# A change to a kernel

A Trainium2 kernel in raw Bass. Each change is traced through the code before it is run; then its result is given, and at the end why.

## The inputs

From the reference program:

~~~python
D_MODEL = 1024
BATCH = 1
SEQ = 512
DEPTH = 1
D_SSM = 512
SSM_GROUP = 16
N_SSM_GROUPS = D_SSM // SSM_GROUP
SSM_STATE = 64
D_ATTN = 512
HEAD_DIM = 64
N_HEADS = D_ATTN // HEAD_DIM
D_MIX = D_SSM + D_ATTN
D_IN = D_SSM + 3 * D_ATTN
MOBA_BLOCK = 256
MOBA_TOPK = 3
Q_CHUNK = 32
N_BUCKETS = 32
MAX_DISTANCE = 128
N_MEM = 256
X_HEADS = 4
X_HEAD_DIM = 128
D_X = X_HEADS * X_HEAD_DIM
D_FF = 2816
CONV_W = 3
EPS = 1e-6
NEG = -1e30
kernel_name = 'hybrid_s5_moba_memxattn_convffn'
~~~

The reference program's inputs, by name, type and shape:

~~~text
x: float32 [1, 512, 1024]
mem: float32 [1, 256, 1024]
norm_mix: float32 [1, 1024]
w_in: float32 [1, 1024, 2048]
attn_qn: float32 [1, 64]
attn_kn: float32 [1, 64]
ssm_lam_re: float32 [1, 32, 64]
ssm_lam_im: float32 [1, 32, 64]
ssm_log_step: float32 [1, 32]
ssm_b_re: float32 [1, 32, 64, 16]
ssm_b_im: float32 [1, 32, 64, 16]
ssm_c_re: float32 [1, 32, 16, 64]
ssm_c_im: float32 [1, 32, 16, 64]
ssm_d: float32 [1, 512]
ssm_w_glu: float32 [1, 512, 512]
ssm_b_glu: float32 [1, 512]
gnorm_ssm: float32 [1, 512]
gnorm_attn: float32 [1, 512]
w_out: float32 [1, 1024, 1024]
rel_bias: float32 [32, 8]
norm_xattn: float32 [1, 1024]
norm_mem: float32 [1, 1024]
x_wq: float32 [1, 1024, 512]
x_wkv: float32 [1, 1024, 1024]
x_wo: float32 [1, 512, 1024]
x_qn: float32 [1, 128]
x_kn: float32 [1, 128]
norm_ffn: float32 [1, 1024]
ffn_w_up: float32 [1, 1024, 5632]
ffn_conv_w: float32 [1, 3, 1, 5632]
ffn_conv_b: float32 [1, 5632]
ffn_w_down: float32 [1, 2816, 1024]
~~~

## The kernel

This version passes the check below. Parts that the changes do not touch are left out, as marked.

~~~python
import math
from contextlib import ExitStack
import numpy as np
import concourse.bass as bass
from concourse import mybir
T = 512
TT = T // 128
D = 1024
KD = D // 128
DS = 512
G, CG, NS = 32, 16, 64
GP = G // 2
H, HD = 8, 64
M = 256
MT = M // 128
XH, XD = 4, 128
DF = 2816
FT = DF // 128
EPS = 1e-6
NEG = -1e30
NB, MAXD = 32, 128
L = 8
NC = T // L
QG = 8
NQ = G // QG
QP = QG // 2
GAINS = [("norm_xattn", 8), ("norm_mem", 8), ("norm_ffn", 8), ("gnorm_ssm", 4),
         ("gnorm_attn", 4), ("ssm_d", 4), ("ssm_b_glu", 4), ("x_qn", 1), ("x_kn", 1),
         ("attn_qn", 1), ("attn_kn", 1)]
N_GAIN = len(GAINS) + 2
COL = {}
_at = 0
for _n, _k in GAINS:
    COL[_n] = _at
    _at += _k
NG = _at
U_SSM, U_Q, U_K, U_V, U_MK, U_MV = 0, 4, 8, 12, 16, 20
# ... lines 38 to 51 stand in the diff
TURN2 = round((2 * math.pi - TURN1) * 2 ** 22) / 2 ** 22
TURN3 = 2 * math.pi - TURN1 - TURN2
TOP = 3.141592
def bucket_table():
    t = np.zeros((NB + 1, 384), np.float32)
    half = NB // 2
    for y in range(384):
        dist = 255 - y
        if dist < 0:
            t[NB, y] = 1.0
            continue
        b = dist
        if dist >= half:
            b = min(half + int(math.log(dist / half) / math.log(MAXD / half) * (NB - half)), NB - 1)
        t[b, y] += 1.0
        t[NB - 1, y] -= 1.0
    return t
def layer(nc, A, out):
    f32, f32r = mybir.dt.float32, mybir.dt.float32r
    ALU, ACT, AX = mybir.AluOpType, mybir.ActivationFunctionType, mybir.AxisListType
    scr_u = nc.dram_tensor("scr_u", (DS, L, NC), f32).ap()
    scr_y = nc.dram_tensor("scr_y", (NQ, 128, QG, NC), f32).ap()
    scr_t = nc.dram_tensor("scr_t", (H * 384,), f32).ap()
    scr_b = nc.dram_tensor("scr_b", (128 * H * 384,), f32).ap()
    ctx = ExitStack()
    with ctx:
        def sb(name, shape, dt=f32):
            return ctx.enter_context(nc.sbuf_tensor(name, shape, dt))
        def sem(name):
            return ctx.enter_context(nc.semaphore(name))
        wring = sb("wring", [128, 4, 2, 1024], f32r)
        xs = sb("xs", [128, 2, KD, T], f32r)
        bs = sb("bs", [128, 2, 2048], f32r)
        raw = sb("raw", [128, 2, 2048])
        ident = sb("ident", [128, 128])
        ones = sb("ones", [128, 1])
# ... lines 88 to 130 left out
        mkrow = region(R0 + 4096, MT, 512)
# ... lines 132 to 137 left out
        uT = region(R1, NQ, T)
        xv = region(R1, MT, 512)
        yT = region(R0 + 5376, NQ, T)
# ... lines 141 to 159 left out
        memr = mrow.rearrange("p (t d) -> p t d", t=MT)
        ccol_flat = ccol[:, :, :].rearrange("p a b -> p (a b)")
        pb = [ctx.enter_context(nc.psum_tensor(f"pb{i}", [128, 512], f32)) for i in range(8)]
# ... lines 163 to 170 left out
        t_in = [sem(f"t_in{q}") for q in range(NQ)]
        sy_out = [sem(f"sy_out{q}") for q in range(NQ)]
        y_in = [sem(f"y_in{q}") for q in range(NQ)]
# ... lines 174 to 194 left out
        w1p_ready, ca_ready = sem("w1p_ready"), sem("ca_ready")
        ab_ready, pw_ready = sem("ab_ready"), sem("pw_ready")
        mem_ready, zz_ready = sem("mem_ready"), sem("zz_ready")
        gelu_ready, glu_in, hb_ready = sem("gelu_ready"), sem("glu_in"), sem("hb_ready")
        y2_ready, ysq_ready, ysum_ready = sem("y2_ready"), sem("ysq_ready"), sem("ysum_ready")
        ym_ready = sem("ym_ready")
        logit_ready, pv_done = sem("logit_ready"), sem("pv_done")
        rl_ready, rlrow_ready, ya_ready = sem("rl_ready"), sem("rlrow_ready"), sem("ya_ready")
        yasq_ready, yasum_ready = sem("yasq_ready"), sem("yasum_ready")
        conv_ready, gate_ready = sem("conv_ready"), sem("gate_ready")
        hff_ready, res_ready = sem("hff_ready"), sem("res_ready")
        XO_BANK, W_BANK = (0, 2, 1, 7), (0, 1, 2, 0, 3, 1, 2, 3)
        uses, fills = {}, [0] * 8
        def use(bank, name):
            uses[name] = (bank, fills[bank])
            fills[bank] += 1
        def plan():
            use(4, "nmix"); use(5, "lam")
            for b in range(4):
                use(b, f"xa{b}")
            for b in range(4):
                use(4 + b, f"xc{b}")
            use(6, "cr"); use(7, "cm"); use(4, "xb"); use(5, "par"); use(6, "relb")
            for m in range(4):
                use(m, f"u{m}")
            def four(pre):
                for i in range(4):
                    use(6 + i % 2, f"{pre}{i}")
            for p in "qkv":
                for t in range(TT):
                    use(t, f"{p}{t}")
            for q in range(NQ):
                use(4, f"w1r{q}"); use(5, f"w1i{q}"); use(6, f"ka{q}"); use(7, f"kb{q}")
                use(4, f"vr{q}"); use(5, f"vi{q}")
                if q > 0:
# ... lines 230 to 238 stand in the diff
            use(0, "mk0"); use(1, "mk1"); use(0, "mv0"); use(1, "mv1")
            use(2, "z0"); use(0, "z1"); use(1, "z2"); use(2, "z3")
            use(5, "kx0"); use(3, "kx1")
            for t in range(TT):
                for half in range(2):
                    use((2 * t + half) % 3, f"g{t}{half}")
            for t in range(TT):
                for half in range(2):
                    use((2 * t + half + 2) % 4, f"o{t}{half}")
                    use(4 + (2 * t + half) % 4, f"x2{t}{half}")
            for t in range(TT):
                use(t % 3, f"qx{t}"); use(min(t, 2), f"qxt{t}")
            for s in range(TT * XH):
                use(3 + s % 3, f"xs{s}"); use(6, f"xp{s}")
            for t in range(TT):
                use(7, f"xpv{t}"); use(XO_BANK[t], f"xo{t}")
                for half in range(2):
                    use(W_BANK[2 * t + half], f"w{t}{half}")
            for t in range(TT):
                for half in range(2):
                    use(4 + (2 * t + half) % 4, f"x3{t}{half}")
            for j in range(2 * FT):
                use(j % 4, f"f{j}")
            for b in range(8):
                use(b, f"d{b}")
        plan()
        DONE = {m: f"u{m}" for m in range(4)}
        DONE.update({U_Q + 3: "q3", U_K + 3: "k3", U_V + 3: "v3", U_MK + 3: "mk1", U_MV + 3: "mv1",
                     U_GLU: "z1", U_GLU + 1: "z3", U_OUT + 2: "g30", U_OUT + 3: "g31",
                     U_OA + 2: "o30", U_OA + 3: "o31", U_XQ + 3: "qx3", U_XO + 1: "w30", U_XO + 3: "w31"})
        DONE.update({U_UP + j: f"f{j}" for j in range(2 * FT)})
        def wait_unit(eng, u, r=0):
            if u in DONE:
                bank, n = uses[DONE[u]]
                eng.wait_ge(bank_full[bank], r + (n + 1))
            else:
                eng.wait_ge(unit_used, r * 4 + sum(v not in DONE for v in range(u + 1)))
        def fill(pe, name, r=0):
            bank, n = uses[name]
            if n > 0:
                pe.wait_ge(bank_free[bank], r + n)
            return pb[bank]
        def filled(ins, name):
            ins.then_inc(bank_full[uses[name][0]], 1)
        def read(eng, name, r=0):
            bank, n = uses[name]
            eng.wait_ge(bank_full[bank], r + (n + 1))
            return pb[bank]
        def drained(ins, name):
            ins.then_inc(bank_free[uses[name][0]], 1)
        def after_drain(eng, name, r=0):
            bank, n = uses[name]
            eng.wait_ge(bank_free[bank], r + (n + 1))
        X_DONE = TT * (H // 2 - 1)
        def pt_evac(eng, copy, s):
            if s >= 4:
                pair = s // 2 - 2
                if pair % 4 == 3:
                    read(eng, f"pv{pair // 4}")
                else:
                    eng.wait_ge(pv_done, pair + 1 - pair // 4)
            n = (s // H + 1) * 128
            p = read(eng, f"pt{s}")
            ins = copy(ptb[:, s % 4, 0:n], p[:, 0:n])
            if s != SS_AT:
                drained(ins, f"pt{s}")
            return p
# ... lines 306 to 373 left out
        def unit_gain(u):
            if U_OA <= u < U_XQ:
                return COL["gnorm_attn"] + 2 * ((u - U_OA) // 2)
# ... lines 377 to 379 left out
        def split_hi(act, u, r=0):
            if u == 0:
                act.wait_ge(first_in, 16)
            else:
                act.wait_ge(raw_in[u // 2 % 2], r * 16 + 16 * (u // 4 + 1))
            if u >= 4:
                wait_unit(act, u - 4, r)
            g = unit_gain(u)
            if g is None:
                ins = nc.scalar.activation(w_unit(u, 0), raw_unit(u), ACT.Copy)
            else:
                for k in range(2):
                    ins = nc.scalar.activation(w_unit(u, 0)[:, k, :], raw_unit(u)[:, k, :], ACT.Copy,
                                               scale=gcol[:, g + k:g + k + 1])
            ins.then_inc(hi_done, 1)
        def split_lo(dve, u, r=0):
            dve.wait_ge(hi_done, r * 4 + (u + 1))
            g = unit_gain(u)
            if g is None:
                ins = nc.vector.tensor_tensor(w_unit(u, 1), raw_unit(u), w_unit(u, 0).bitcast(f32), ALU.subtract)
            else:
                for k in range(2):
                    ins = nc.vector.scalar_tensor_tensor(
                        out=w_unit(u, 1)[:, k, :], in0=raw_unit(u)[:, k, :], scalar=gcol[:, g + k:g + k + 1],
                        in1=w_unit(u, 0)[:, k, :].bitcast(f32), op0=ALU.mult, op1=ALU.subtract)
            ins.then_inc(lo_done, 1)
# ... lines 406 to 414 left out
        EV = [("x", TT, D), ("mem", MT, D), ("q", TT * H, HD), ("k", TT * H, HD), ("mk", MT * XH, XD),
# ... lines 416 to 444 left out
        def _(sync):
# ... lines 446 to 474 left out
            for t in range(MT):
# ... lines 476 to 514 left out
            for q in range(1, NQ):
# ... lines 516 to 519 left out
            sync.wait_ge(su_out, 16 * (NQ - 1))
            u_read(slice(QG, G), u_in)
            sync.wait_ge(tab_out, 16)
            for q in range(NQ - 1):
# ... lines 524 to 528 left out
            after_drain(sync, f"vi{NQ - 1}")
# ... lines 530 to 535 left out
            y_back(NQ - 1)
            load_chunk(sync, 13)
            sync.wait_ge(zz_ready, NQ)
# ... lines 539 to 559 left out
        def _(pool):
# ... lines 561 to 684 left out
            def glu_input(q):
                pool.wait_ge(gelu_ready, q + 1)
                link(nc.gpsimd.tensor_copy(xs[:, 0, 4 + q, :], yT[:, q, :]))
                nc.gpsimd.tensor_tensor(xs[:, 1, 4 + q, :], yT[:, q, :], xs[:, 0, 4 + q, :].bitcast(f32), ALU.subtract)\
                    .then_inc(glu_in, 1)
# ... lines 690 to 693 left out
            pow_event(EVN["mk"])
# ... lines 695 to 722 left out
        def _(act):
# ... lines 724 to 745 left out
            split_hi(act, 0)
# ... lines 747 to 751 left out
            split_hi(act, 1)
# ... lines 753 to 760 left out
            split_hi(act, 2)
            split_hi(act, 3)
# ... lines 763 to 765 left out
            split_hi(act, U_Q)
# ... lines 767 to 775 left out
            act.wait_ge(mem_in, 16 * MT)
            for t in range(MT):
                row_square(act, "mem", t, memr[:, t, :])
            drained(A_(xbc, read(act, "xb")[:, :], ACT.Copy), "xb")
            split_hi(act, U_Q + 1)
# ... lines 781 to 833 left out
            split_hi(act, 6)
            weights_in(0)
            load_chunk(act, 4)
            split_hi(act, 7)
# ... lines 838 to 842 left out
            split_hi(act, 8)
            split_hi(act, 9)
            after_drain(act, "u3")
            rows("q", qk)
            split_hi(act, 10)
            inv_root("q")
            split_hi(act, 11)
# ... lines 850 to 853 left out
            split_hi(act, 12)
# ... lines 855 to 857 left out
            split_hi(act, 13)
# ... lines 859 to 861 left out
            split_hi(act, 14)
# ... lines 863 to 866 left out
            split_hi(act, 15)
            load_chunk(act, 8)
            split_hi(act, 16)
            for i in range(4):
                m_hi(i)
            split_hi(act, 17)
# ... lines 873 to 875 left out
            split_hi(act, 18)
            rows("v", vrow, (0,))
            kernels_in(3)
            for t in range(1, TT):
                rows("v", vrow, (t,))
                kt_evac(t - 1)
            split_hi(act, 19)
            kt_evac(TT - 1)
            load_chunk(act, 10)
            split_hi(act, 20)
            for q in range(3):
                gelu(q)
            split_hi(act, 21)
            def mem_rows(name, dst, t):
                c = EVC["mem"] + t
                drained(A_(dst[:, t, :], read(act, f"{name}{t}")[:, :], ACT.Copy, scale=rs[:, c:c + 1]), f"{name}{t}")
            def tile_hi(name, dst):
                A_(dst, read(act, name)[:, :].rearrange("p (a n) -> p a n", a=4), ACT.Copy).then_inc(act_hi, 1)
            def ya_square(t):
                act.wait_ge(ym_ready, 4)
                after_drain(act, f"pv{t}")
                if t >= 1:
                    act.wait_ge(yasum_ready, t)
                A_(yasq[:, :, :].rearrange("p a n -> p (a n)"), yrow[:, t, :], ACT.Square).then_inc(yasq_ready, 1)
            def ya_hi(t):
                after_drain(act, f"pv{t}")
                A_(xs[:, 0, 4:8, t * 128:(t + 1) * 128], yrow[:, t, :].rearrange("p (a n) -> p a n", a=4), ACT.Copy)\
                    .then_inc(act_hi, 1)
            def factors_in(t):
                drained(A_(yrow[:, t, :], read(act, f"rl{t}")[:, :], ACT.Copy), f"rl{t}")
            def kx_in(i):
                drained(A_(kxT[:, 2 * i:2 * i + 2, :].rearrange("p h m -> p (h m)"), read(act, f"kx{i}")[:, :],
                           ACT.Copy, scale=gcol[:, COL["x_kn"]:COL["x_kn"] + 1]), f"kx{i}")
            def probabilities(s):
                n = (s // H + 1) * 128
                if s >= 4:
                    read(act, f"pt{s - 4}")
                p = read(act, f"sc{s}")
# ... lines 914 to 939 stand in the diff
                if s in YA_AT:
# ... lines 941 to 954 stand in the diff
            ya_square(TT - 1)
            def x_hi(name, t):
                for half in range(2):
                    tile_hi(f"{name}{t}{half}", xs[:, 0, 4 * half:4 * half + 4, t * 128:(t + 1) * 128])
            def h_square(name, last_add, event, i, t):
                after_drain(act, f"{last_add}{t}1")
                row_square(act, event, i, hres[:, t, :])
            for t in range(TT):
                if t == TT - 1:
                    split_hi(act, U_XQ)
                    split_hi(act, U_XQ + 1)
                    split_hi(act, U_XQ + 2)
                h_square("x2", "o", "x2", t, t)
                if t >= 1:
                    x_hi("x2", t - 1)
            split_hi(act, U_XQ + 3)
            x_hi("x2", TT - 1)
            act.wait_ge(x2r_ready, 1)
            def qx_rows(t):
                c = EVC["x2"] + t
                drained(A_(qk[:, t, :], read(act, f"qx{t}")[:, :], ACT.Copy, scale=rs[:, c:c + 1]), f"qx{t}")
            def xo_hi(t):
                tile_hi(f"xo{t}", bs[:, 0, :].rearrange("p (a n) -> p a n", a=4)[:, :, t * 128:(t + 1) * 128])
            qx_rows(0)
            qx_rows(1)
            def x_probabilities(s):
                if s >= 2:
                    read(act, f"xp{s - 2}")
                p = read(act, f"xs{s}")
                act.wait_ge(logit_ready, TT * H + s + 1)
                drained(A_(pbuf[:, s % 2, 0:M], p[:, 0:M], ACT.Exp, bias=nmx[:, 32 + s:33 + s],
                           accum_out=lsum[:, 32 + s:33 + s]), f"xs{s}")
            x_probabilities(0)
            for s in range(TT * XH):
                if s % 2 == 1:
# ... lines 990 to 996 left out
                if s in XO_AT:
                    split_hi(act, U_XO + XO_AT.index(s))
# ... lines 999 to 1003 left out
            split_hi(act, U_UP)
            x_hi("x3", 1)
            h_square("x3", "w", "x32", 0, 2)
            split_hi(act, U_UP + 1)
            split_hi(act, U_UP + 2)
            h_square("x3", "w", "x33", 0, 3)
            split_hi(act, U_UP + 3)
            x_hi("x3", 2)
            x_hi("x3", 3)
            def up_round(i, first=False, split=None):
                for j in range(4):
# ... lines 1015 to 1019 left out
                    split_next(act, split_hi, i, j)
# ... lines 1021 to 1035 left out
            with act.Fori(0, FT // 4 - 1) as r:
                for n in range(4, 8):
                    split_hi(act, U_DOWN + n, r)
                    down_hi(n, r)
            for n in range(FT // 4 * 4, FT):
                split_hi(act, U_DOWN + n)
                down_hi(n)
        @block.vector
        def _(dve):
# ... lines 1045 to 1049 left out
            V = nc.vector
            def tt(o, a, b, op):
                return V.tensor_tensor(o, a, b, op)
            def ts(o, a, s1, s2, o1, o2):
                return V.tensor_scalar(o, a, s1, s2, o1, o2)
            def stt(o, a, s1, b, o1, o2):
                return V.scalar_tensor_tensor(out=o, in0=a, scalar=s1, in1=b, op0=o1, op1=o2)
# ... lines 1057 to 1078 left out
            def head_event(name, src, tiles, heads, pre, last=True):
                for t in tiles:
# ... lines 1081 to 1084 left out
                    else:
                        sqr = qk[:, 3, :] if name == "mk" else sqr_late
                        link(tt(sqr, src[:, t, :], src[:, t, :], ALU.mult))
                    c = EVC[name] + at * heads
                    link(V.reduce_sum(sq[:, c:c + heads], sqr.rearrange("p (h n) -> p h n", h=heads), AX.X))
# ... lines 1090 to 1098 left out
            V.memset(ones[:, :], 1.0).then_inc(ones_ok, 1)
            V.memset(quart[:, :], math.pi / 2)
            dve.wait_ge(ones_ok, 1)
            one = ones[:, 0:1].to_broadcast([128, NC])
            V.tensor_tensor_scan(kidx[:, :], one, one, -1.0, ALU.mult, ALU.add)
            V.memset(relb[NB:NB + 1, :], NEG).then_inc(relb_ok, 1)
            p = read(dve, "nmix")
            drained(V.tensor_copy(nmix[:, :], p[:, 0:KD]), "nmix")
# ... lines 1107 to 1118 left out
            def turn_step():
                link(V.tensor_scalar_mul(c(19), c(7), L / (2 * math.pi)))
                link(V.tensor_scalar_add(c(20), c(19), MAGIC))
                link(stt(c(20), c(20), MAGIC, c(19), ALU.subtract, ALU.subtract))
                link(V.tensor_scalar_add(c(21), c(20), 96.0))
                link(V.tensor_scalar_sub(c(21), c(21), 96.0))
# ... lines 1125 to 1128 left out
            def turns(step):
# ... lines 1130 to 1132 left out
                if step == 1:
                    link(tt(tc, ta, tb, ALU.add))
                    link(V.tensor_scalar_add(tc, tc, MAGIC))
# ... lines 1136 to 1143 left out
            V.tensor_copy(prow[:, 2, :].rearrange("p (b n) -> p b n", b=2),
                          lsrow[:, :].unsqueeze(2).to_broadcast([GP, 2, NS])).then_inc(step_row, 1)
            split_lo(dve, 0)
            p = read(dve, "lam")
            drained(V.tensor_copy(lam[:, :], p[:, 0:3 * GP]), "lam")
            after_drain(dve, "lam")
            V.tensor_scalar_min(c(11), lam[:, 0:GP], -1e-4).then_inc(lre_ready, 1)
            x_half_lo(0, LOW)
            x_half_lo(0, HIGH)
            split_lo(dve, 1)
# ... lines 1154 to 1158 left out
            V.reciprocal(c(12), c(12)).then_inc(den_ready, 1)
            x_half_lo(1, HIGH)
            split_lo(dve, 2)
# ... lines 1162 to 1180 left out
            split_lo(dve, 3)
# ... lines 1182 to 1184 left out
            split_lo(dve, U_Q)
            dve.wait_ge(sq_done, TT + MT)
# ... lines 1187 to 1196 left out
            split_lo(dve, 5)
            u_evac(3)
            turns(2)
            split_lo(dve, 6)
            turns(3)
            split_lo(dve, 7)
            def m_lo(i):
                p = read(dve, f"m{i}")
                dve.wait_ge(act_hi, n_hi[0] + 2)
                for j in range(2):
                    cc = COL["norm_mem"] + 2 * i + j
                    at = slice(i * 512 + j * M, i * 512 + (j + 1) * M)
                    ins = lo_of(p[:, j * M:(j + 1) * M], bs[:, 0, at], bs[:, 1, at], gcol[:, cc:cc + 1])
                drained(ins, f"m{i}")
            def scan(q):
# ... lines 1212 to 1228 left out
                for g in range(QP):
                    decay = sp[:, 6, q * QP + g:q * QP + g + 1].to_broadcast([128, NC])
                    V.tensor_tensor_scan(i1[:, g, :], decay, r1[:, g, :], 0.0, ALU.mult, ALU.add)
                    last = V.tensor_tensor_scan(r0[:, g, :], decay, i0[:, g, :], 0.0, ALU.mult, ALU.add)
# ... lines 1233 to 1249 left out
            split_lo(dve, 8)
            split_lo(dve, 9)
            head_event("q", qk, range(TT), H, "q")
            split_lo(dve, 10)
# ... lines 1254 to 1256 left out
            V.tensor_scalar_mul(hbglu[:, :], gcol[:, b:b + 4], 0.5).then_inc(hb_ready, 1)
            split_lo(dve, 11)
            root("mem", mem_ready)
            scan(1)
            split_lo(dve, 12)
            split_lo(dve, 13)
            skip_in(0)
            head_event("k", qk, (0, 1), H, "k", False)
            split_lo(dve, 14)
# ... lines 1266 to 1269 left out
            split_lo(dve, 15)
            split_lo(dve, 16)
            head_rows("k", qk, range(TT), H, HD)
            skip_in(1)
            split_lo(dve, 17)
            split_lo(dve, 18)
            scan(3)
            V.memset(bias[:, :, 0:256], 0.0).then_inc(far_zero, 1)
            split_lo(dve, 19)
            skip_in(2)
            split_lo(dve, 20)
            dve.wait_ge(far_zero, 1)
            dve.wait_ge(bias_in, 16)
            def normalise(bank, l0, heads, width, t):
                p = read(dve, bank)
                link(V.reciprocal(rl[:, 0:heads], lsum[:, l0:l0 + heads]))
                drained(tt(yrow[:, t, :].rearrange("p (h n) -> p h n", h=heads),
                           p[:, :].rearrange("p (h n) -> p h n", h=heads),
                           rl[:, 0:heads].unsqueeze(2).to_broadcast([128, heads, width]), ALU.mult), bank)
                after_drain(dve, bank)
            def tile_lo(name, hi, lo, last=True):
                ins = lo_of(read(dve, name)[:, :].rearrange("p (a n) -> p a n", a=4), hi, lo)
                drained(ins, name)
            def ya_scale(t):
                p = read(dve, f"pv{t}")
                after_drain(dve, f"rl{t}")
                drained(tt(yrow[:, t, :], p[:, :], yrow[:, t, :], ALU.mult), f"pv{t}")
            def ya_lo(t):
                at = slice(t * 128, (t + 1) * 128)
                lo_of(yrow[:, t, :].rearrange("p (a n) -> p a n", a=4), xs[:, 0, 4:8, at], xs[:, 1, 4:8, at])\
                    .then_inc(ya_ready, 1)
            def inverse_sums(t):
                after_drain(dve, f"sc{H * t + H - 1}")
                V.reciprocal(rl[:, H * t:H * t + H], lsum[:, H * t:H * t + H]).then_inc(rl_ready, 1)
            def residual(name, t, half, factor=1.0):
                o = hres[:, t, half * 512:(half + 1) * 512]
                drained(stt(o, read(dve, name)[:, :], factor, o, ALU.mult, ALU.add), name)
            def g_residual(n):
                residual(f"g{n // 2}{n % 2}", n // 2, n % 2, rs[:, EVC["ss"] + n // 2:EVC["ss"] + n // 2 + 1])
            def logits(s):
                h, n = s % H, (s // H + 1) * 128
                p = read(dve, f"sc{s}")
                V.tensor_tensor_reduce(out=p[:, 0:n], in0=p[:, 0:n], in1=bias[:, h, 512 - n:512], scale=-1.0,
# ... lines 1313 to 1328 stand in the diff
                if s > H and s % H == 2:
                    ya_scale(s // H - 1)
                if s == 5:
                    skip_in(3)
                if s in (MK_ROWS_AT, MK_ROWS_AT + 1):
                    t = s - MK_ROWS_AT
# ... lines 1335 to 1351 stand in the diff
                    if at == s:
                        g_residual(n)
                if s - 1 in SPLIT_AT:
                    split_lo(dve, SPLIT_AT[s - 1])
            inverse_sums(TT - 1)
            pt_evac(dve, V.tensor_copy, TT * H - 1)
            split_lo(dve, U_OA + 2)
            ya_scale(TT - 1)
            split_lo(dve, U_OA + 3)
            for n in range(len(G_ADD_AT), 2 * TT):
                g_residual(n)
            ya_lo(TT - 1)
            p = read(dve, "sa")
            drained(V.tensor_copy(ev(sq, "ya"), p[:, 0:TT]), "sa")
            after_drain(dve, "sa")
            mean_sq("ya")
            root("ya")
            def x_lo(name, t):
                for half in range(2):
                    at = (slice(4 * half, 4 * half + 4), slice(t * 128, (t + 1) * 128))
                    tile_lo(f"{name}{t}{half}", xs[:, 0, at[0], at[1]], xs[:, 1, at[0], at[1]])
            for half in range(2):
                for t in range(TT):
                    after_drain(dve, f"g{t}{half}")
            for t in range(TT):
                for half in range(2):
                    c = EVC["ya"] + t
                    if t == TT - 1 and half == 0:
                        split_lo(dve, U_XQ)
                    residual(f"o{t}{half}", t, half, rs[:, c:c + 1])
                if t == TT - 1:
                    split_lo(dve, U_XQ + 1)
                    split_lo(dve, U_XQ + 2)
                if t >= 1:
                    x_lo("x2", t - 1)
            dve.wait_ge(sq_done, TT + MT + TT)
            mean_sq("x2")
            split_lo(dve, U_XQ + 3)
            root("x2", x2r_ready)
            x_lo("x2", TT - 1)
            def qx_event(t):
                head_event(f"qx{t}", qk, [t], XH, "qx")
            def qx_rows(t):
                head_rows(f"qx{t}", qk, [t], XH, XD)
# ... lines 1396 to 1403 left out
            def x3_mean(t):
                dve.wait_ge(sq_done, 2 * TT + MT + t + 1)
# ... lines 1406 to 1417 left out
            def row_max(s):
                p = read(dve, f"xs{s}")
                V.tensor_reduce(nmx[:, 32 + s:33 + s], p[:, 0:M], AX.X, ALU.max, negate=True)\
                    .then_inc(logit_ready, 1)
            row_max(0)
            for s in range(TT * XH):
# ... lines 1424 to 1428 left out
                if s >= 2 and s % 2 == 0:
                    xp_evac(dve, V.tensor_copy, s - 1)
# ... lines 1431 to 1438 left out
                if s - 1 in XO_AT:
                    split_lo(dve, U_XO + XO_AT.index(s - 1))
# ... lines 1441 to 1444 left out
            xp_evac(dve, V.tensor_copy, TT * XH - 1)
# ... lines 1446 to 1453 left out
            split_lo(dve, U_UP)
            x_lo("x3", 1)
            x3_mean(2)
            split_lo(dve, U_UP + 1)
            w_residual(3)
            x3_rows(2)
            split_lo(dve, U_UP + 2)
            x3_mean(3)
            split_lo(dve, U_UP + 3)
# ... lines 1463 to 1466 left out
            def up_round(i):
                for j in range(4):
# ... lines 1469 to 1475 left out
                    split_next(dve, split_lo, i, j)
# ... lines 1477 to 1492 left out
            with dve.Fori(0, FT // 4 - 1) as r:
                for n in range(4, 8):
                    split_lo(dve, U_DOWN + n, r)
                    down_lo(n, r)
            for n in range(FT // 4 * 4, FT):
                split_lo(dve, U_DOWN + n)
# ... lines 1499 to 1504 left out
        def _(pe):
# ... lines 1506 to 1509 left out
            def used(ins, u):
                if u in DONE:
                    filled(ins, DONE[u])
                else:
                    ins.then_inc(unit_used, 1)
            def cols_unit(u, kts, xhi, bank_names, halfway=None):
                pe.wait_ge(lo_done, u + 1)
                wh, wl = w_unit(u, 0), w_unit(u, 1)
                for i, name in enumerate(bank_names):
# ... lines 1519 to 1524 left out
                    filled(last, name)
            def rows_tile(u, u0, units, act_tile, t, tiles, name):
# ... lines 1527 to 1529 left out
                p = fill(pe, name) if j == 0 else pb[uses[name][0]]
# ... lines 1531 to 1534 left out
                if j == units - 1:
                    filled(last, name)
# ... lines 1537 to 1546 left out
            def mk_tile(n):
                rows_tile(U_MK + n // MT, U_MK, 4, m_tile, n % MT, MT, f"mk{n % MT}")
            def mv_tile(n):
                rows_tile(U_MV + n // MT, U_MV, 4, m_tile, n % MT, MT, f"mv{n % MT}")
            pe.wait_ge(ident_ok, 1)
            def x_transposes(t):
                pe.wait_ge(x_in[t], 16)
                half, name = t // 2, f"x{'ac'[t // 2]}"
                for d in range(KD):
                    p = pb[4 * half + d // 2]
# ... lines 1557 to 1560 left out
                    if t % 2 == 1 and d % 2 == 1:
                        filled(last, f"{name}{d // 2}")
            def u_half(u, half):
# ... lines 1564 to 1566 left out
                at, p = slice(half * 256, half * 256 + 256), pb[uses[f"u{u}"][0]]
# ... lines 1568 to 1572 left out
                if half == 1:
                    filled(last, f"u{u}")
            pe.wait_ge(nrow_in, 16)
            p = fill(pe, "nmix")
            filled(tr(p[:, 0:KD], nrow[:, :]), "nmix")
            for i in range(12):
                mm(pb[7][:, 0:128], ident[:, :], ident[:, :])
# ... lines 1580 to 1585 left out
            filled(last, "lam")
# ... lines 1587 to 1593 left out
            def token_factors(name, event):
                p = fill(pe, name)
                for t in range(TT):
                    cc = EVC[event] + t
                    last = mm(p[:, t * 128:(t + 1) * 128], rs[:, cc:cc + 1].to_broadcast([128, 128]), ident[:, :])
                filled(last, name)
            u_unit(2)
            pe.wait_ge(c_in, 16 * 4)
            for i, name in enumerate(("cr", "cm")):
# ... lines 1603 to 1605 left out
                filled(last, name)
# ... lines 1607 to 1615 left out
            filled(tr(p[:, 152:240], crow[:, 1, :]), "par")
# ... lines 1617 to 1619 left out
            filled(mm(p[0:H, 0:384], relb[:, :], qk[0:NB + 1, 3, 0:384]), "relb")
            def m_transposes(i):
                if i == 0:
                    pe.wait_ge(mem_in, 16 * MT)
# ... lines 1624 to 1627 left out
                filled(last, f"m{i}")
            def weights_in(q):
                pe.wait_ge(w1p_ready, q + 1)
                for i, n in enumerate("ri"):
# ... lines 1632 to 1634 left out
                    filled(last, f"w1{n}{q}")
            def kernels_in(q):
                pe.wait_ge(ca_ready, q + 1)
                p = [fill(pe, f"k{n}{q}") for n in "ab"]
                for a in range(QP):
                    at = slice(a * (L + 1) * CG, a * (L + 1) * CG + L * CG)
                    for part in range(2):
                        for b in range(2):
# ... lines 1643 to 1645 left out
                            if a == QP - 1 and part == 1:
                                filled(last, f"k{'ab'[b]}{q}")
            def states_in(q):
# ... lines 1649 to 1651 left out
                for i, n in enumerate("ri"):
# ... lines 1653 to 1658 left out
                    filled(last, f"v{n}{q}")
            def outputs(q, a):
# ... lines 1661 to 1666 left out
                p = [pb[uses[f"y{n}{q}"][0]] for n in "eo"]
# ... lines 1668 to 1671 left out
                for part in range(2):
                    for b in range(2):
# ... lines 1674 to 1676 left out
                        if a == QP - 1 and part == 1:
                            filled(last, f"y{'eo'[b]}{q}")
            def head_transposes(pre, base, src, t):
# ... lines 1680 to 1683 left out
                filled(last, f"{pre}{t}")
# ... lines 1685 to 1730 left out
            def scores(s):
                t, j = s // H, s % H // 2
                p = [fill(pe, f"sc{s + b}") for b in range(2)]
                for a in range(t + 1):
                    for b in range(2):
# ... lines 1736 to 1738 left out
                        if a == t:
                            filled(last, f"sc{s + b}")
            def prob_transposes(pre, sc, s, tiles, ring, last_of_fill=True):
                after_drain(pe, f"{sc}{s}")
                p = fill(pe, f"{pre}{s}")
                for a in range(tiles):
                    last = tr(p[:, a * 128:(a + 1) * 128], pbuf[:, s % ring, a * 128:(a + 1) * 128])
                if last_of_fill:
                    filled(last, f"{pre}{s}")
            def values(s):
                t, j = s // H, s % H // 2
                after_drain(pe, f"pt{s}")
                after_drain(pe, f"pt{s + 1}")
                p = fill(pe, f"pv{t}") if j == 0 else pb[uses[f"pv{t}"][0]]
                for a in range(t + 1):
                    for b in range(2):
                        at = (s % H + b) * HD
                        last = mm(p[b * HD:(b + 1) * HD, j * 128:(j + 1) * 128], vrow[:, a, at:at + HD],
                                  ptb[:, (s + b) % 4, a * 128:(a + 1) * 128], a == 0, a == t)
                if j == H // 2 - 1:
                    filled(last, f"pv{t}")
                else:
                    last.then_inc(pv_done, 1)
            def factors(t):
                pe.wait_ge(rlrow_ready, t + 1)
                p = fill(pe, f"rl{t}")
                for j in range(4):
                    last = tr(p[:, j * 128:(j + 1) * 128], yrow[:, t, j * 128:(j + 1) * 128])
                filled(last, f"rl{t}")
            def x_values(s):
                t, h = s // XH, s % XH
                after_drain(pe, f"xp{s}")
                p = fill(pe, f"xpv{t}") if h == 0 else pb[uses[f"xpv{t}"][0]]
                for a in range(MT):
                    last = mm(p[:, h * XD:(h + 1) * XD], ptb[:, s % 2, a * 128:(a + 1) * 128],
                              xv[:, a, h * XD:(h + 1) * XD], a == 0, a == MT - 1)
                if h == XH - 1:
                    filled(last, f"xpv{t}")
                else:
                    last.then_inc(pv_done, 1)
            NMK = 2 * TT + MT
            def glu_half(m, half):
                u, at = U_GLU + m // 2, slice(m % 2 * 128, m % 2 * 128 + 128)
                pe.wait_ge(lo_done, u + 1)
                p = pb[uses[f"z{m}"][0]] if half else fill(pe, f"z{m}")
                for k in (2 * half, 2 * half + 1):
                    last = mm3(p[:, :], w_unit(u, 0)[:, k, at], w_unit(u, 1)[:, k, at], xs[:, 0, 4 + k, :],
                               xs[:, 1, 4 + k, :], k == 0, k == 3)
                if half == 1:
                    filled(last, f"z{m}")
            def piece(t, u, j, half, units, act_tile, name):
                if t == 0:
                    pe.wait_ge(lo_done, u + 1)
                p = fill(pe, name(t, half)) if j == 0 else pb[uses[name(t, half)][0]]
                for k in range(2):
                    kk = 2 * j + k
                    last = mm3(p[:, :], act_tile(0, kk, t), act_tile(1, kk, t), w_unit(u, 0)[:, k, :],
                               w_unit(u, 1)[:, k, :], kk == 0, kk == 2 * units - 1)
                if j == units - 1:
                    filled(last, name(t, half))
                elif t == TT - 1:
                    last.then_inc(unit_used, 1)
            def sout_piece(t, i):
                if t == 0:
                    pe.wait_ge(ym_ready, 4 if i >= 2 else 2)
                piece(t, U_OUT + i, i // 2, i % 2, 2, x_tile, lambda t, half: f"g{t}{half}")
            def tile_transposes(name, src):
                p = fill(pe, name)
                for a in range(4):
                    last = tr(p[:, a * 128:(a + 1) * 128], src[:, a * 128:(a + 1) * 128])
                filled(last, name)
            def kx_transposes(i):
                pe.wait_ge(xn_ready, NMK)
                p = fill(pe, f"kx{i}")
                for h in range(2):
                    for t in range(MT):
                        last = tr(p[:, h * M + t * 128:h * M + (t + 1) * 128],
                                  mkrow[:, t, (2 * i + h) * XD:(2 * i + h + 1) * XD])
                filled(last, f"kx{i}")
            for t in range(TT):
                after_drain(pe, f"qt{t}")
                after_drain(pe, f"kt{t}")
            scores(0)
            for a in range(QP):
                outputs(3, a)
# ... lines 1824 to 1854 stand in the diff
            factors(TT - 1)
            def out_piece(t, i):
                piece(t, U_OA + i, i // 2, i % 2, 2, lambda part, k, t: x_tile(part, 4 + k, t), lambda t, half: f"o{t}{half}")
            def xq_piece(t, i):
                piece(t, U_XQ + i, i, 0, 4, x_tile, lambda t, half: f"qx{t}")
            def xo_piece(t, i):
                piece(t, U_XO + i, i % 2, i // 2, 2, o_tile, lambda t, half: f"w{t}{half}")
            def h_transposes(name, t, src):
                for half in range(2):
                    tile_transposes(f"{name}{t}{half}", src[:, half * 512:(half + 1) * 512])
            def x2_transposes(t):
                after_drain(pe, f"o{t}0")
                after_drain(pe, f"o{t}1")
                h_transposes("x2", t, hres[:, t, :])
            for t in range(TT):
                if t == 1:
                    pe.wait_ge(yasum_ready, TT)
                    p = fill(pe, "sa")
                    for i in range(TT):
                        last = mm(p[:, i:i + 1], yasum[:, i, :], ones[:, 0:1])
                    filled(last, "sa")
                pe.wait_ge(ya_ready, t + 1)
                for i in range(4):
                    out_piece(t, i)
                if t >= 1:
                    x2_transposes(t - 1)
            def x2_ready(t):
                after_drain(pe, f"x2{t}0")
                after_drain(pe, f"x2{t}1")
            for t in range(2):
                x2_ready(t)
                for i in range(4):
                    xq_piece(t, i)
                if t == 0:
                    x2_transposes(TT - 1)
            def qx_transposes(t):
                pe.wait_ge(xn_ready, NMK + t + 1)
                tile_transposes(f"qxt{t}", qk[:, t, :])
            def x_scores(s):
# ... lines 1894 to 1897 left out
                filled(mm(p[:, 0:M], qT[:, h, t * 128:(t + 1) * 128], kxT[:, h, :]), f"xs{s}")
# ... lines 1899 to 1914 left out
            for s in range(TT * XH):
# ... lines 1916 to 1927 left out
                prob_transposes("xp", "xs", s, MT, 2)
# ... lines 1929 to 1944 left out
            def up_half(k, half):
# ... lines 1946 to 1949 left out
                p = pb[uses[f"f{k}"][0]]
# ... lines 1951 to 1953 left out
                if half == 1:
                    filled(last, f"f{k}")
# ... lines 1956 to 1963 left out
            with pe.Fori(1, FT // 2) as i:
                for j in range(4):
# ... lines 1966 to 1970 left out
                    filled(last, f"f{j}")
            def down_unit(n, r=0):
# ... lines 1973 to 1975 left out
                for b in range(8):
                    t, half = b // 2, b % 2
                    p = fill(pe, f"d{b}") if n == 0 else pb[b]
# ... lines 1979 to 1989 left out
            for b in range(8):
                t, half = b // 2, b % 2
                cols = slice(half * 512, (half + 1) * 512)
                for n in range(FT - 3, FT):
# ... lines 1994 to 1998 left out
                    last = mm3(pb[b][:, :], bs[:, 0, at], bs[:, 1, at], w_unit(u, 0)[:, 0, cols], w_unit(u, 1)[:, 0, cols],
                               False, n == FT - 1)
                filled(last, f"d{b}")
# ... lines 2002 to 2020 left out
~~~

## The check

Each version is built for the chip and then run in the instruction-level simulator with its race detector on. The run must end, and the outputs must be finite and agree with the reference within bounds. A version can fail by a data race, a semaphore race, a deadlock, NaN or inf, wrong values, a read of memory that it has not written, or a refusal by the build. The simulator fills memory that was never written with NaN and refuses most reads of bytes that still belong to an earlier tile. The race detector takes semaphore waits and drains, with what follows from them, as order. Queue order serves between TensorE's matmuls and transposes, except in the row-tile case below; on another engine it does not order a compute instruction's write after an earlier compute instruction's read, whatever the distance. It also counts as data races, when nothing orders them, two engines on one PSUM bank and 32-partition quadrant, reads included; two matmuls from different row tiles of one tiling mode into one bank and quadrant; and two Pool instructions in which different Q7 cores both read or both write the same 16 partitions, the cores being counted from each operand's start partition. A wait on an engine's compute instruction covers its earlier compute instructions. Most reads of SBUF or PSUM bytes last written under another tensor's name are refused, padding included.

## Change 1, to the kernel above

~~~diff
--- before.py
+++ after.py
@@ -38,14 +38,13 @@
 U_GLU, U_OUT, U_XQ, U_XO, U_UP, U_DOWN = 24, 26, 34, 38, 42, 86
 U_OA = U_OUT + 4
 U_END = U_DOWN + FT
-MV_AT = [0, 1, 2, 3, 4, 5, 6, 7]
 GLU_AT = [8, 10, 12, 14]
-SS_AT, MK_ROWS_AT = 20, 2
-SOUT_AT = [(16, 0, 0), (17, 0, 1), (18, 1, 0), (20, 0, 2), (21, 0, 3), (22, 1, 2), (24, 1, 1), (25, 1, 3), (26, 2, 0),
-           (26, 2, 2), (27, 2, 1), (28, 2, 3), (28, 3, 0), (29, 3, 1), (30, 3, 2), (31, 3, 3)]
-G_ADD_AT = [23, 23, 24, 26, 27, 29, 31]
+SS_AT, MK_ROWS_AT = 19, 2
+SOUT_AT = [(16, 0, 0), (16, 0, 1), (18, 1, 0), (20, 0, 2), (20, 0, 3), (22, 1, 2), (22, 1, 1), (24, 1, 3), (24, 2, 0),
+           (26, 2, 2), (26, 2, 1), (28, 2, 3), (28, 3, 0), (30, 3, 1), (30, 3, 2), (30, 3, 3)]
+G_ADD_AT = [21, 21, 23, 25, 27, 29]
 XO_AT = [4, 5, 6, 8]
-SPLIT_AT = {0: 22, 1: 23, 2: 24, 4: 25, 8: 26, 9: 27, 13: 28, 16: 29, 29: 30, 30: 31, 31: 32}
+SPLIT_AT = {0: 22, 1: 23, 2: 24, 4: 25, 8: 26, 9: 27, 13: 28, 16: 29, 29: 30, 31: 31}
 YA_AT = [20, 22, 27]
 MAGIC = 12582912.0
 TURN1 = 6.28125
@@ -230,9 +229,9 @@
                     four(("qt", "m", "kt")[q - 1])
                 use(6, f"ye{q}"); use(7, f"yo{q}")
             for s in range(TT * H):
-                use(3 + s % 3, f"sc{s}"); use(6, f"pt{s}")
                 if s >= H and s % H == 0:
                     use(6, f"rl{s // H - 1}")
+                use(3 + s % 3, f"sc{s}"); use(6, f"pt{s}")
             for t in range(TT):
                 use(7, f"pv{t}")
             use(6, "rl3"); use(6, "sa")
@@ -914,26 +913,26 @@
                 act.wait_ge(logit_ready, s + 1)
                 drained(A_(pbuf[:, s % 4, 0:n], p[:, 0:n], ACT.Exp, scale=-1.0, bias=nmx[:, s:s + 1],
                            accum_out=lsum[:, s:s + 1]), f"sc{s}")
+            act.wait_ge(mem_ready, 1)
+            mem_rows("mk", mkrow, 0)
             probabilities(0)
             y_out(3)
-            act.wait_ge(mem_ready, 1)
-            for t in range(MT):
-                mem_rows("mk", mkrow, t)
+            mem_rows("mk", mkrow, 1)
             for s in range(TT * H):
-                if s % 2 == 1 and s - 1 != SS_AT:
+                if s % 2 == 1:
                     pt_evac(act, lambda o, i: A_(o, i, ACT.Copy), s - 1)
                 if s + 1 < TT * H:
                     probabilities(s + 1)
-                if s > H and s % H == 1:
+                if s >= H and s % H == 0:
                     factors_in(s // H - 1)
                 if s in SPLIT_AT:
                     split_hi(act, SPLIT_AT[s])
                 if s == 5:
                     gelu(3)
-                if s - 2 in MV_AT[6:]:
-                    mem_rows("mv", xv, s - 2 - MV_AT[6])
-                if s - 2 in GLU_AT:
-                    m = GLU_AT.index(s - 2)
+                if s in (7, 8):
+                    mem_rows("mv", xv, s - 7)
+                if s - 1 in GLU_AT:
+                    m = GLU_AT.index(s - 1)
                     if m == 0:
                         act.wait_ge(hb_ready, 1)
                     drained(A_(sg[:, m, :], read(act, f"z{m}")[:, :], ACT.Tanh, scale=0.5, bias=hbglu[:, m:m + 1]), f"z{m}")
@@ -941,14 +940,15 @@
                     ya_square(YA_AT.index(s))
                 if s - 1 in YA_AT:
                     ya_hi(YA_AT.index(s - 1))
-                if s - 4 in GLU_AT:
-                    c = GLU_AT.index(s - 4)
+                if s - 3 in GLU_AT:
+                    c = GLU_AT.index(s - 3)
                     act.wait_ge(y2_ready, c + 1)
                     g = COL["gnorm_ssm"] + c
                     A_(xs[:, 0, c, :], yT[:, c, :], ACT.Copy, scale=gcol[:, g:g + 1]).then_inc(act_hi, 1)
                     A_(sg[:, c, :], yT[:, c, :], ACT.Square).then_inc(ysq_ready, 1)
             kx_in(0)
             kx_in(1)
+            split_hi(act, U_OA + 2)
             factors_in(TT - 1)
             split_hi(act, U_OA + 3)
             ya_hi(TT - 1)
@@ -1313,16 +1313,17 @@
                                        scalar=3.0e38, op0=ALU.add, op1=ALU.min,
                                        accum_out=nmx[:, s:s + 1]).then_inc(logit_ready, 1)
             logits(0)
+            logits(1)
             split_lo(dve, 21)
             for s in range(TT * H):
-                if s + 1 < TT * H:
+                if s % 2 == 1 and s + 1 < TT * H:
                     logits(s + 1)
+                    logits(s + 2)
                 if s >= H and s % H == 0:
                     inverse_sums(s // H - 1)
                 if s >= 2 and s % 2 == 0:
-                    pt_evac(dve, V.tensor_copy, s - 1)
+                    p = pt_evac(dve, V.tensor_copy, s - 1)
                 if s == SS_AT + 1:
-                    p = pt_evac(dve, V.tensor_copy, SS_AT)
                     drained(V.tensor_copy(ev(sq, "ss"), p[:, 384:384 + TT]), f"pt{SS_AT}")
                     after_drain(dve, f"pt{SS_AT}")
                     mean_sq("ss")
@@ -1335,17 +1336,17 @@
                     head_event("mk", mkrow, [t], XH, "mk", t == MT - 1)
                 if s == MK_ROWS_AT + 3:
                     head_rows("mk", mkrow, range(MT), XH, XD)
-                if s - 5 in GLU_AT:
-                    cc = GLU_AT.index(s - 5)
+                if s - 4 in GLU_AT:
+                    cc = GLU_AT.index(s - 4)
                     g = gcol[:, COL["gnorm_ssm"] + cc:COL["gnorm_ssm"] + cc + 1]
                     lo_of(yT[:, cc, :], xs[:, 0, cc, :], xs[:, 1, cc, :], g).then_inc(ym_ready, 1)
                 if s - 1 in YA_AT:
                     ya_lo(YA_AT.index(s - 1))
-                if s - 3 in GLU_AT:
-                    m = GLU_AT.index(s - 3)
+                if s - 2 in GLU_AT:
+                    m = GLU_AT.index(s - 2)
                     after_drain(dve, f"z{m}")
                     stt(yT[:, m, :], sg[:, m, :], 1.0, yT[:, m, :], ALU.add, ALU.mult).then_inc(y2_ready, 1)
-                if s == SS_AT + 3:
+                if s == SS_AT + 2:
                     root("ss")
                     dve.wait_ge(h_in, 16 * TT)
                 for n, at in enumerate(G_ADD_AT):
@@ -1824,31 +1825,32 @@
                 mk_tile(4 + a)
             for t in range(TT):
                 after_drain(pe, f"v{t}")
-            for s in range(TT * H):
-                if s in MV_AT:
-                    mv_tile(MV_AT.index(s))
-                for half in range(2):
-                    if s - half in GLU_AT:
-                        if s == GLU_AT[0]:
-                            pe.wait_ge(glu_in, NQ)
-                        glu_half(GLU_AT.index(s - half), half)
+            for s in range(0, TT * H, 2):
+                if s < H:
+                    mv_tile(s)
+                    mv_tile(s + 1)
+                if s in GLU_AT:
+                    for half in range(2):
+                        pe.wait_ge(glu_in, 2 + 2 * half)
+                        glu_half(GLU_AT.index(s), half)
                 for at, t, i in SOUT_AT:
                     if at == s:
                         sout_piece(t, i)
-                if s % 2 == 0 and s + 2 < TT * H:
+                if s >= H and s % H == 0:
+                    factors(s // H - 1)
+                if s + 2 < TT * H:
                     scores(s + 2)
-                if s > H and s % H == 1:
-                    factors(s // H - 1)
-                if s % 2 == 1 and s >= 3:
-                    values(s - 3)
-                prob_transposes("pt", "sc", s, s // H + 1, 4, s != SS_AT)
-                if s == SS_AT:
+                prob_transposes("pt", "sc", s, s // H + 1, 4)
+                if s >= 2:
+                    values(s - 2)
+                prob_transposes("pt", "sc", s + 1, s // H + 1, 4, s + 1 != SS_AT)
+                if s + 1 == SS_AT:
                     pe.wait_ge(ones_ok, 1)
                     pe.wait_ge(ysum_ready, 1)
-                    p = pb[uses[f"pt{s}"][0]]
+                    p = pb[uses[f"pt{SS_AT}"][0]]
                     for t in range(TT):
                         last = mm(p[:, 384 + t:385 + t], sg[:, 0, t * 128:(t + 1) * 128], ones[:, 0:1])
-                    filled(last, f"pt{s}")
+                    filled(last, f"pt{SS_AT}")
             kx_transposes(0)
             kx_transposes(1)
             values(TT * H - 2)
~~~

### Trace

1. The hunks, in order.
- Constants: MV_AT is gone, SS_AT goes 20→19, SOUT_AT and G_ADD_AT (now 6 entries) are re-timed, and SPLIT_AT's tail `30: 31, 31: 32` becomes `31: 31`. These touch the weight ring, `hi_done`, `lo_done`, and banks 0-2.
- plan(): `rl` is used before `sc`/`pt` of the same s (bank 6).
- ACT: mk rows are split around `probabilities(0)`; evacuation, `factors_in`, mv and GLU points move; `split_hi(act, U_OA + 2)` is added after the loop.
- DVE: logits go in pairs; the separate `pt_evac` call for SS_AT merges into the ordinary one; GLU points shift; `root("ss")` moves to SS_AT+2.
- PE: the loop steps by 2; mv tiles, GLU halves, factors, scores, transposes and values are regrouped; the SS sums move to pt19.

2. Opening of the pipeline. Does pairing block? PE does `scores(0)` (sc0 bank 3, sc1 bank 4), then at s=0 mv tiles 0 and 1. mv1 in bank 1 needs mk1 drained. ACT drains mk0, runs `probabilities(0)` (logit_ready 1, from `logits(0)`), `y_out(3)`, then mk1. PE has already issued `outputs(3, a)`, so nothing here needs a later PE instruction. `scores(2)` fills sc2 (bank 5) and sc3 (bank 3), the latter after sc0 drains. DVE at s=1 runs logits(2) and (3). It closes.

3. Probability transposes. pt0 is copied by ACT at s=1, pt1 by DVE at s=2. At PE s=2 the order is scores(4), pt2 (fill needs pt1 drained), values(0), pt3. `pt_evac` for s=4 (ACT trip 5) wants pv_done≥1, and values(0) was issued at PE s=2. It closes.

4. Block boundary, s=8. PE runs `factors(0)`, scores(10), pt8, values(6). Bank 6 order is pt7, rl0, pt8, which the moved `use` line matches. factors waits rlrow_ready 1; DVE's `inverse_sums(0)` at s=8 waits sc7's drain, which ACT gives on trip 6. The Pool lines between rl_ready and rlrow_ready are left out. pt7's drain is DVE's `pt_evac` at s=8. `factors_in(0)` on ACT follows `probabilities(9)`; logits 8 and 9 ran at DVE s=7 on scores from PE s=6. pv0 is filled by values(6), and pv1's first write at s=10 waits `ya_scale(0)` at DVE s=10. It closes.

5. GLU and SS. At PE s=8 `glu_in` ≥2 precedes half 0 (k=0,1) and ≥4 precedes half 1 (k=2,3), matching `gelu_ready, q + 1`. z0..z3 come at s=8,10,12,14; ACT Tanh at 9,11,13,15; DVE y2 at 10,12,14,16; ACT Square at 11,13,15,17; DVE ym at 12,14,16,18. SOUT at 16 needs ym 2 (s=14), and at 20 needs ym 4 (s=18). pt19 covers 3·128=384 columns, so sums at 384-387 sit clear of it. DVE trip 20 copies pt19 without draining it, then drains with the sum copy using the `p` now kept. It closes on the printed lines; Pool's ysum lines are left out.

6. SOUT banks. g11 (bank 0) at s=22 waits g00, drained at DVE s=21, after `root("ss")` at 21. g20 (bank 1, s=24) waits g01, also drained at 21. g21 (bank 2, s=26) waits g10, drained at 23. g30 (bank 0, s=28) waits g11, at 25. g31 (bank 1, s=30) waits g20, at 27. g21 drains at 29, and the tail loop takes n=6,7. All fills precede their readers; no cycle.

7. Weight units on ACT. Units 22-29 come from trips 0,1,2,4,8,9,13,16. Unit 30 is at trip 29, needing unit 26 used, given by SOUT (28,3,0). Unit 31 is at trip 31, needing unit 27, given by (30,3,1). Unit 32 is the new `split_hi(act, U_OA + 2)`: U_OA = 26+4 = 30, so it is 32, waiting g30, filled by (30,3,2). Unit 33 follows. ACT's sequence is complete.

8. The same units on DVE. The line is `if s - 1 in SPLIT_AT: split_lo(dve, SPLIT_AT[s - 1])` with s in 0..31. Trip 30 gives s−1=29, hence unit 30. Trip 31 gives s−1=30, no longer a key. Key 31 would need s=32, which the loop never reaches. Does a line after the loop make unit 31? The printed sequence is `inverse_sums(TT - 1)`, `pt_evac(...)`, `split_lo(dve, U_OA + 2)` (32), `ya_scale(TT - 1)`, `split_lo(dve, U_OA + 3)` (33). None is 31. Formerly key 30 gave unit 31 at trip 31, and key 31's unit 32 came from the explicit line after the loop. The new key 31 therefore loses `split_lo` of 31 altogether.

9. Following the counts. Units 0..30 make lo_done 31; unit 32 makes it 32; unit 33 makes it 33. PE's `piece` at t=0 does `pe.wait_ge(lo_done, u + 1)`:
- U_OA: 31, passes.
- U_OA+1: 32, passes after unit 32's low part, and multiplies with a low part of ring slot 3 last written for unit 27: old but finite bytes of the same ring, and ordered before.
- U_OA+2: 33, passes, filling o00.
- U_OA+3: 34, while only 33 has been given.

10. Can anything raise lo_done to 34? The next low split on DVE is `split_lo(dve, U_XQ)`, inside the residual loop under `if t == TT - 1 and half == 0`. Before it DVE must do `residual("o00")`, then `residual("o01")`, which reads o01 through bank_full. o01 is filled only by `out_piece(0, 3)` (j=1, half=1), the very instruction PE is held at. lo_done is incremented in `split_lo`, and all its printed calls are on DVE. So PE waits for DVE's unit 34 and DVE waits for PE's o01. ACT then stops too: its h_square("x2") waits o01's drain. The cycle does not depend on timing.

11. Is a race met earlier at the stale slot? The read of slot 3's high part is behind lo_done≥32, raised by unit 32's low part, which waited hi_done≥33; a wait on an ACT compute instruction covers its earlier compute ones, unit 31's high split among them. The old low part was ordered by lo_done long before. No unordered access appears there, and a wrong product never reaches an output.

12. Ranking: the missing low split of unit 31 is certain on every schedule. Its wrong low product is masked by the stall that follows at once at `out_piece(0, 3)`. The remaining regrouping closes where its lines are printed. The forecast is a deadlock between PE and DVE at the start of the attention output projection.

Verdict before the run: it deadlocks (chance of passing: 3 in 100).

### Result

The version deadlocked.

~~~text
DeadlockException: Deadlock detected!
simulate(): machine quiescent with 33 timeline(s) still parked — deadlock:
  core 0 I-1154: parked on SemWait { wait: SyncWait { sync_type: semaphore, id: 161, ant_name: Some("bank_free3"), wait_mode: sem_ge_imm, wait_value: Some(18), wait_reg: None }, receive_overhead_ns: 4 }
  core 0 I-2232: parked on SemWait { wait: SyncWait { sync_type: semaphore, id: 156, ant_name: Some("bank_full6"), wait_mode: sem_ge_imm, wait_value: Some(54), wait_reg: None }, receive_overhead_ns: 7 }
  core 0 I-246: parked on SemWait { wait: SyncWait { sync_type: semaphore, id: 148, ant_name: Some("lo_done"), wait_mode: sem_ge_imm, wait_value: Some(34), wait_reg: None }, receive_overhead_ns: 0 }
  core 0 I-4537: parked on SemWait { wait: SyncWait { sync_type: semaphore, id: 148, ant_name: Some("lo_done"), wait_mode: sem_ge_imm, wait_value: Some(34), wait_reg: None }, receive_overhead_ns: 29 }
[cut]
~~~

## Trying a fix

Steps 8 to 10 find it: DVE never splits unit 31, hence `lo_done` 34. One detail differs: `bank_full6` 54 is `read(dve, "sa")`, before any residual, filled by PE only after `out_piece(0, 3)`; `bank_free3` 18 is o01's drain. The missing split belongs before unit 32's.

~~~diff
--- before.py
+++ after.py
@@ -1357,4 +1357,5 @@
             inverse_sums(TT - 1)
             pt_evac(dve, V.tensor_copy, TT * H - 1)
+            split_lo(dve, U_OA + 1)
             split_lo(dve, U_OA + 2)
             ya_scale(TT - 1)
~~~

DVE now splits units 30, 31, 32, 33 in order, so `lo_done` reaches 34 before `read(dve, "sa")`. The new line waits `hi_done` 32, which ACT gives on trip 31 once PE's (30, 3, 1) has used unit 27, and none of that needs a later DVE instruction. Key 31 stays for ACT. The residual risk is a race in the regrouped part or at the output projection, which the stall may have kept from showing. Chance of passing: 86 in 100.

The patched version passed the check.

The run confirms the cause: with the low split of unit 31 added, the program ends and passes, though it was not run on a chip. This is a cure: it adds the missing work and keeps the change whole. DVE makes that split after the loop rather than on trip 31. Key `30: 31` in place of `31: 31` in `SPLIT_AT` would be another place to mend (not run). "before any residual" is false: `g_residual` calls `residual` earlier; it is before the residuals of o.

## Why change 1 failed

Each weight unit needs one low split on DVE, since `piece` waits at t = 0 for `u + 1` of them. The rule comes from the code. Before the change the largest key that carried a DVE split was 30, the last that `s - 1` can reach, and the explicit calls after the loop took over from unit 32. The semaphore cycle is in the program itself, so a chip would hang too (not run).

The trace in hindsight. Step 8 decided it, by testing key 31 against DVE's `s - 1`; steps 9 and 10 carried it to the stall. Step 10 is false in one point: DVE does not get as far as o00 or o01, but stops at `read(dve, "sa")`. The two engines are still held by each other. The patched version settles the doubts of steps 4 and 5, which rested on left-out Pool lines for `rlrow_ready` and `ysum_ready`: the regrouped loop passes the simulator with them. The stale low part named in step 9 is cured there by the same added line.

To carry over. When a table keyed by loop trip serves two engines and one reads it a trip late, check that the late engine does the work of every key, in the loop or after it, and count the increments against each wait after the loop: here the waits for 31, 32 and 33 passed, and only the one for 34 held.
